# A change to a kernel

A Trainium2 kernel in raw Bass. Each change is traced through the code before it is run; then its result is given, and at the end why.

## The inputs

From the reference program:

~~~python
D_MODEL = 1024
BATCH = 1
SEQ = 1024
DEPTH = 1
CHUNK = 64
Q_BLOCK = 128
D_PLE = 256
D_MIX = D_MODEL
RET_WIDTH = D_MIX // 2
RET_HEADS = 4
RET_HEAD_DIM = RET_WIDTH // RET_HEADS
MLA_HEADS = 4
MLA_NOPE_DIM = 128
MLA_ROPE_DIM = 64
MLA_V_DIM = (D_MIX - RET_WIDTH) // MLA_HEADS
MLA_QK_DIM = MLA_NOPE_DIM + MLA_ROPE_DIM
Q_LORA = 256
KV_LORA = 128
D_FF = -(-8 * D_MODEL // (3 * 256)) * 256
ROPE_BASE = 10000.0
RMS_EPS = 1e-6
GN_EPS = 1e-5
IN_SIZES = (RET_WIDTH, RET_WIDTH, RET_WIDTH, RET_WIDTH, Q_LORA, KV_LORA, MLA_ROPE_DIM)
IN_COLS = sum(IN_SIZES)
IN_SPLITS = tuple(int(v) for v in np.cumsum(IN_SIZES)[:-1])
kernel_name = "hybrid_retention_mla_block"
_drawn_inputs = setup_inputs
def setup_inputs(seed: int = 0) -> dict:
    key = jax.random.key(seed)
    ks = jax.random.split(key, 20)
    f32 = jnp.float32
    def w(k, shape, fan_in):
        return jax.random.normal(k, shape, f32) * (fan_in ** -0.5)
    def gain(k, shape):
        return 1.0 + 0.02 * jax.random.normal(k, shape, f32)
    start = jax.random.randint(ks[2], (BATCH, 1), 0, 4096, dtype=jnp.int32)
    positions = (start + jnp.arange(SEQ, dtype=jnp.int32)[None, :]).astype(jnp.int32)
    return {
        "x": jax.random.normal(ks[0], (BATCH, SEQ, D_MODEL), f32),
        "p": jax.random.normal(ks[1], (DEPTH, BATCH, SEQ, D_PLE), f32),
        "positions": positions,
        "mix_norm_g": gain(ks[3], (DEPTH, D_MODEL)),
        "w_in": w(ks[4], (DEPTH, D_MODEL, IN_COLS), D_MODEL),
        "q_norm_g": gain(ks[5], (DEPTH, Q_LORA)),
        "w_uq": w(ks[6], (DEPTH, Q_LORA, MLA_HEADS * MLA_QK_DIM), Q_LORA),
        "kv_norm_g": gain(ks[7], (DEPTH, KV_LORA)),
        "w_ukv": w(ks[8], (DEPTH, KV_LORA, MLA_HEADS * (MLA_NOPE_DIM + MLA_V_DIM)), KV_LORA),
        "w_o": w(ks[9], (DEPTH, D_MIX, D_MODEL), D_MIX),
        "ffn_norm_g": gain(ks[10], (DEPTH, D_MODEL)),
        "w_ffn_gate": w(ks[11], (DEPTH, D_MODEL, D_FF), D_MODEL),
        "w_ffn_up": w(ks[12], (DEPTH, D_MODEL, D_FF), D_MODEL),
        "w_ffn_down": w(ks[13], (DEPTH, D_FF, D_MODEL), D_FF),
        "ple_norm_g": gain(ks[14], (DEPTH, D_MODEL)),
        "w_ple_gate": w(ks[15], (DEPTH, D_MODEL, D_MODEL), D_MODEL),
        "w_ple_proj": w(ks[16], (DEPTH, D_PLE, D_MODEL), D_PLE),
        "final_norm_g": gain(ks[17], (D_MODEL,)),
    }
def setup_inputs(seed=0):
    import zlib
    import numpy as np
    out = dict(_drawn_inputs(seed))
    spreads = {}
    factors = {'mix_norm_g': 3.549,
     'q_norm_g': 8.0,
     'kv_norm_g': 8.0,
     'ffn_norm_g': 4.538,
     'ple_norm_g': 8.0,
     'final_norm_g': 2.872}
    for name, (base, spread) in spreads.items():
        noise = np.random.default_rng([zlib.crc32(name.encode()), seed]).standard_normal(out[name].shape)
        drawn = base * np.exp(spread * noise) if base else spread * noise
        out[name] = __import__('jax').numpy.asarray(drawn.astype(out[name].dtype))
    for name, factor in factors.items():
        out[name] = (out[name] * factor).astype(out[name].dtype)
    return out
~~~

## The kernel

This version passes the check below. Parts that the changes do not touch are left out, as marked.

~~~python
from contextlib import ExitStack
import numpy as np
import concourse.bass as bass
from concourse import mybir
F32 = mybir.dt.float32
F32R = mybir.dt.float32r
I32 = mybir.dt.int32
U16 = mybir.dt.uint16
ALU = mybir.AluOpType
ACT = mybir.ActivationFunctionType
AXX = mybir.AxisListType.X
P = 128
S = 1024
D = 1024
T = S // P
# ... lines 16 to 57 left out
def build(nc, t_in, out):
    ctx = ExitStack()
    with ctx:
        def sb(name, shape, dt=F32):
            return ctx.enter_context(nc.sbuf_tensor(name, shape, dt))
        def sem(name):
            return ctx.enter_context(nc.semaphore(name))
        X = sb("X", [P, T * D])
# ... lines 66 to 72 left out
        GB = sb("GB", [P, D])
# ... lines 74 to 77 left out
        PIH = sb("PIH", [P, 1])
        GNE = sb("GNE", [P, 1])
        ST = sb("ST", [P, 128])
        GK = sb("GK", [P, 3 * K])
        PS = ctx.enter_context(nc.psum_tensor("PS", [P, 8, HALF], F32))
        ident = CST[:, C_IDENT:C_IDENT + P]
        X3 = X[:, :].rearrange("p (t n) -> p t n", t=T)
# ... lines 85 to 90 left out
        def tmp(a, n):
            return TMP[:, a:a + n]
        def bank(b, n=HALF):
            return PS[:, b, 0:n]
# ... lines 95 to 110 left out
        s_warm, w_even_hi, w_even_lo = sem("s_warm"), sem("w_even_hi"), sem("w_even_lo")
        s_x = [sem(f"s_x{i}") for i in range(4)]
# ... lines 113 to 121 left out
        def raw(m):
            return RAW[:, (m % 4) * 1024:(m % 4) * 1024 + 1024]
# ... lines 124 to 127 left out
        def split_hi(e, m, dst, src, more=0):
            arrived(e, m, more * 4)
            nc.scalar.copy(dst, src).then_inc(w_hi, 1)
        def split_lo(e, m, dst, hi, src, more=0):
# ... lines 132 to 143 left out
        def mixed_hi(gains, g, c, src, n=HALF):
# ... lines 145 to 148 left out
        def mixed_lo(gains, g, c, src, n=HALF):
# ... lines 150 to 154 left out
        def product(dst, tile, slot, n=HALF, before=None):
            tok = slice(tile * P, tile * P + P)
            for k in range(K):
                if before:
                    before(k)
                w_h, w_l = big(slot, 0, k, n), big(slot, 1, k, n)
                nc.tensor.matmul(dst, HTH[:, k, tok], w_h, start=(k == 0), stop=False)
                nc.tensor.matmul(dst, HTH[:, k, tok], w_l, start=False, stop=False)
                last = nc.tensor.matmul(dst, HTL[:, k, tok], w_h, start=False, stop=(k == K - 1))
            return last
# ... lines 165 to 186 left out
        def turned_hi(e, s, t):
            e.wait_ge(s.turned, t + 1)
            for j in range(2):
                src = bank(2 * (t % 2) + j).rearrange("p (k n) -> p k n", k=4)
                nc.scalar.copy(HTH[:, 4 * j:4 * j + 4, t * P:t * P + P], src).then_inc(s.hi, 1)
        def turned_lo(e, s, t):
            for j in range(2):
                e.wait_ge(s.hi, 2 * t + j + 1)
                src = bank(2 * (t % 2) + j).rearrange("p (k n) -> p k n", k=4)
# ... lines 196 to 247 left out
        def pool_setup(e):
            nc.gpsimd.memset(IDLE, 0.0).then_inc(s_setup, 1)
            nc.gpsimd.memset(NEGH[:, :], -0.5).then_inc(s_setup, 1)
            nc.gpsimd.memset(PIH[:, :], float(np.pi / 2)).then_inc(s_setup, 1)
            nc.gpsimd.memset(GNE[:, :], GN_EPS).then_inc(s_setup, 1)
            e.wait_ge(s_setup, 4)
        def pool_1(e):
            pool_setup(e)
            def latent_rstd(t):
# ... lines 257 to 262 left out
                nc.gpsimd.tensor_tensor(c, ST[:, 16 + 2 * t:18 + 2 * t], NEGH[:, 0:2], ALU.pow).then_inc(lat_rstd, 1)
# ... lines 264 to 268 left out
        def act_1(e):
            def squares(t):
                e.wait_ge(s_x[t % 4], 16 * (t // 4 + 1))
# ... lines 272 to 274 left out
            def high(t, k=0, n=K):
                e.wait_ge(s_e[t % 4], 16 * (t // 4 + 1))
                d = slice(t * P, t * P + P)
                nc.scalar.copy(HTH[:, k:k + n, d], rows_turned(t)[:, k:k + n]).then_inc(n_mix.hi, n // 4)
# ... lines 279 to 286 left out
            nc.scalar.activation(ST[:, 120:121], PIH[:, 0:1], ACT.Square).then_inc(s_warm, 1)
# ... lines 288 to 310 left out
        def latent_squares(e, t):
# ... lines 312 to 317 left out
            nc.scalar.activation(SINK_Q, b[:, 0:QL], ACT.Square, scale=r, accum_out=ST[:, 16 + 2 * t:17 + 2 * t]).then_inc(ckv_out, 1)
            nc.scalar.activation(SINK_KV, b[:, QL:QL + KVL], ACT.Square, scale=r,
                                 accum_out=ST[:, 17 + 2 * t:18 + 2 * t]).then_inc(ckv_out, 1)
# ... lines 321 to 343 left out
        def tables_act(e):
# ... lines 345 to 348 left out
            nc.scalar.activation(COS, turns, ACT.Sin, bias=PIH[:, 0:1], scale=-1.0).then_inc(s_sin, 1)
# ... lines 350 to 409 left out
        def pe_1(e):
# ... lines 411 to 416 left out
            for t in range(T):
                e.wait_ge(n_mix.lo, 2 * t + 2 if t else 1)
                product(bank(LAT_AT[t], MLA_IN), t, 1, MLA_IN, first if t == 0 else None).then_inc(lat_done, 1)
        z_proj, z_out = sem("z_proj"), sem("z_out")
# ... lines 421 to 430 left out
        NR = HEADS * T
# ... lines 432 to 459 left out
        def latents_turn(e, t):
# ... lines 461 to 465 left out
            if t in W_QK_AT:
                e.wait_ge(a_w_lo, W_QK_AT.index(t) + 1)
# ... lines 468 to 470 left out
        def latents_hi(e, t):
            if t == 0:
                e.wait_ge(z_proj, NR - T)
# ... lines 474 to 492 left out
        def latent_values(e, t):
            free, count = ((z_out, 2 * NR), (qk_out, NR))[t] if t < 2 else (b_v_out, t - 1)
# ... lines 495 to 497 left out
        def rotary_turn(e, t):
            free, count = ((r_probs, NR), (gn_rows, NR - 1), (r_state, states_before(NR)), (gn_rows, NR),
                           (b_qr, 1), (b_qr, 4), (b_ab, 14), (b_ab, 16))[t]
            e.wait_ge(b_qs, t + 1)
            e.wait_ge(free, count)
            for h in range(HEADS):
                last = nc.tensor.transpose(PS[:, TURN_BANK[t], h * P:h * P + P], QS[t % 2][:, h * P:h * P + P], ident)
            last.then_inc(b_turn, 1)
# ... lines 506 to 521 left out
        def rotary_high(e, t, engine):
# ... lines 523 to 525 left out
            elif t == 1:
# ... lines 527 to 536 left out
        def value_rows(e, t):
            e.wait_ge(b_v, t + 1)
            nc.scalar.copy(VALL[:, t], bank(VALUE_BANK[t])).then_inc(b_v_out, 1)
        def rotary_rows(e, t):
            e.wait_ge(b_turn, t + 1)
            nc.scalar.copy(QRA[:, :, t * P:t * P + P],
                           bank(TURN_BANK[t]).rearrange("p (h n) -> p h n", h=HEADS)).then_inc(b_qr, 1)
        def pe_2(e):
            e.wait_ge(s_ident, 16)
# ... lines 546 to 559 stand in the diff
                u = s - 1
                if 0 <= u < NR:
                    e.wait_ge(rot, 3 * u + 2)
                    if u:
                        e.wait_ge(qk_out, u)
                    nc.tensor.transpose(PS[:, B_T, 0:P], Z(u)[:, 0:P], ident)
                    nc.tensor.transpose(PS[:, B_T, P:2 * P], Z(u)[:, P:2 * P], ident).then_inc(qk_turned, 1)
# ... lines 567 to 597 left out
            rotary_turn(e, 0)
        def act_2(e):
            for s in range(NR + 1):
                if s - NR + T in W_QK_AT:
                    query_weights_hi(e, W_QK_AT.index(s - NR + T))
                if s < NR:
                    e.wait_ge(z_proj, s + 1)
# ... lines 605 to 607 left out
                    b = PS[:, 4 + s % 2]
# ... lines 609 to 614 left out
                if 0 <= u < NR:
# ... lines 616 to 619 left out
                    nc.scalar.copy(QKT[u % 2], bank(B_T, 2 * P)).then_inc(qk_out, 1)
                if s < NR - T and s % 2 == 0:
                    head, c = s // T, s % T // 2
                    if head:
                        e.wait_ge(z_proj, head * T)
                    arrived(e, M_RET + 4 + 4 * head + c)
                    e.wait_ge(s_rawb[c], 16 * (head + 2))
                    mixed_hi(GK, (head + 1) % 2, c, raw(c))
# ... lines 628 to 661 left out
        def dve_2(e):
            e.wait_ge(s_sin, 2)
            e.wait_ge(s_const, 16 * 5)
            for s in range(NR + 3):
                if s - NR + T in W_QK_AT:
                    query_weights_lo(e, W_QK_AT.index(s - NR + T))
# ... lines 668 to 698 left out
                if 0 <= u < NR:
                    e.wait_ge(r_okv, u + 1)
                    nc.vector.bn_stats(ST[:, 68:74], bank(B_O[u % 2], P)).then_inc(gn_stats, 1)
# ... lines 702 to 708 left out
                    elif carried(u):
                        nc.vector.tensor_copy(STATE, bank(B_KV, P)).then_inc(r_state, 1)
                    nc.vector.bn_aggr(ST[:, 64:66], ST[:, 68:74]).then_inc(gn_stats, 1)
# ... lines 712 to 716 left out
                    nc.vector.tensor_scalar(ON[u % 2], bank(B_O[u % 2], P), ST[:, 64:65], ST[:, 66:67],
                                            ALU.subtract, ALU.mult).then_inc(gn_rows, 1)
                if s < NR - T and s % 2 == 0:
                    head, c = s // T, s % T // 2
                    if head:
                        e.wait_ge(z_proj, head * T)
                    e.wait_ge(w_hi, M_RET + 4 + 4 * head + c + 1)
                    mixed_lo(GK, (head + 1) % 2, c, raw(c))
# ... lines 725 to 727 left out
        b_w, b_w_lo, b_v, b_v_out = sem("b_w"), sem("b_w_lo"), sem("b_v"), sem("b_v_out")
        b_q, b_ab, b_rot, b_qs, b_turn, b_qr = (sem("b_q"), sem("b_ab"), sem("b_rot"), sem("b_qs"),
                                                sem("b_turn"), sem("b_qr"))
        q_w, a_w, a_w_lo = sem("q_w"), sem("a_w"), sem("a_w_lo")
        b_qh, o_w_hi, o_w_lo = sem("b_qh"), sem("o_w_hi"), sem("o_w_lo")
        a_proj, a_hi, a_lo = sem("a_proj"), sem("a_hi"), sem("a_lo")
        a_scores, a_max, a_bias = sem("a_scores"), sem("a_max"), sem("a_bias")
# ... lines 735 to 740 stand in the diff
        WQ = [WF[:, WS + p * 1024:WS + p * 1024 + 1024].rearrange("p (h k n) -> p h k n", h=HEADS, k=2) for p in range(2)]
        WR = [WF[:, WS + 2048 + p * 1024:WS + 2560 + p * 1024].rearrange("p (k n) -> p k n", k=2) for p in range(2)]
        WV = [WF[:, WS + 2560 + p * 1024:WS + 3072 + p * 1024] for p in range(2)]
# ... lines 744 to 749 left out
        PT = [tmp(2048, 1024), tmp(3072, 1024)]
        VH = GB[:, :].rearrange("p (t n) -> p t n", t=T)
# ... lines 752 to 776 left out
        W_QK_AT = (3, 5)
        def query_weights(e, pair):
            if pair == 0:
                e.wait_ge(s_att, 64)
            e.wait_ge(lat_lo, W_QK_AT[pair])
            for i in range(2):
                for k in range(2):
                    last = nc.tensor.matmul(W_QK_BANK[:, i, k], RAWU[:, 2 * pair + i, k], RAWK[:, 2 * pair + i],
                                            start=True, stop=True)
            last.then_inc(q_w, 1)
        def query_weights_hi(e, pair):
            e.wait_ge(q_w, pair + 1)
            nc.scalar.copy(WQ[0][:, 2 * pair:2 * pair + 2], W_QK_BANK).then_inc(a_w, 1)
# ... lines 790 to 793 left out
        def latent_weights_hi(e, t):
            if t == 2:
                e.wait_ge(s_att, 64)
                nc.scalar.copy(WR[0], RAWR).then_inc(b_w, 1)
            if t == 4:
                nc.scalar.copy(WV[0], RAWV).then_inc(b_w, 1)
# ... lines 800 to 806 left out
        def act_3a(e):
            for t in range(2, T):
                if t < T - 1:
# ... lines 810 to 822 stand in the diff
        def dve_3a(e):
            for t in range(4, T - 1):
                rotary_products(e, t)
                rotary_low(e, t - 2)
# ... lines 827 to 838 stand in the diff
        def pe_3a(e):
            for t in range(4, T):
                latent_queries(e, t)
                latent_values(e, t)
                if t == T - 1:
                    e.wait_ge(b_qr, 2)
# ... lines 845 to 863 stand in the diff
            three(query_bank(h, b), [([WQ[x][:, h, k] for x in range(2)], [CT[y][:, k, blk] for y in range(2)])
                                     for k in range(2)]).then_inc(a_proj, 1)
        def queries_hi(e, h, b):
            e.wait_ge(a_proj, h * 2 + b + 1)
            blk = slice(b * HALF, (b + 1) * HALF)
            nc.scalar.copy(QT[h % 2][0][:, blk], query_bank(h, b)).then_inc(a_hi, 1)
        def queries_lo(e, h, b):
            e.wait_ge(a_hi, h * 2 + b + 1)
            blk = slice(b * HALF, (b + 1) * HALF)
            nc.vector.tensor_tensor(QT[h % 2][1][:, blk], query_bank(h, b), QT[h % 2][0][:, blk].bitcast(F32),
                                    ALU.subtract).then_inc(a_lo, 1)
# ... lines 875 to 877 left out
        def score_banks(t):
            nb, n = seen(t)
            return PS[:, SCORE_BANK[t]:SCORE_BANK[t] + nb, 0:n]
        def value_part(h, j):
            return VH[:, j] if h == HEADS - 1 else VALL[:, j, h * HD:(h + 1) * HD]
# ... lines 883 to 892 stand in the diff
            tok = slice(t * P, t * P + P)
            q_h, q_l = QT[h % 2]
            nb, width = seen(t)
            for c in range(nb):
                blk = slice(c * width, c * width + max(width, 2 * P))
                dst = bank(SCORE_BANK[t] + c, max(width, 2 * P))
                for i, (a, b) in enumerate(((q_h, KT[0]), (q_h, KT[1]), (q_l, KT[0]), (QRA[:, h], KR[0]), (QRA[:, h], KR[1]))):
                    last = nc.tensor.matmul(dst, a[:, tok], b[:, blk], start=(i == 0), stop=(i == 4))
            last.then_inc(a_scores, 1)
        def pe_turn(e, n):
            t = n % T
            e.wait_ge(a_prob, 2 * n + 2)
            e.wait_ge(a_pt, n)
            if n == 0:
# ... lines 907 to 912 stand in the diff
            if n == (HEADS - 1) * T:
# ... lines 914 to 930 stand in the diff
                    if h * T + m < NR:
                        pe_scores(e, h * T + m)
# ... lines 933 to 948 left out
        def out_weights_hi(e, h, i):
            e.wait_ge(s_att, h * 32 + 96)
            a = h * 1024 + 8192 + i * HALF
            nc.scalar.copy(WF[:, a:a + HALF], RAWO[:, i * HALF:(i + 1) * HALF]).then_inc(o_w_hi, 1)
# ... lines 953 to 957 left out
        def act_exp(e, n):
            t = n % T
            e.wait_ge(a_bias, n + 1)
            if n >= 2:
                e.wait_ge(a_turn, n - 1)
            nb, width = seen(t)
            dst = tmp((t % 2) * 1024, nb * width).rearrange("p (b n) -> p b n", b=nb)
            nc.scalar.activation(dst, score_banks(t), ACT.Exp, bias=ST[:, 76 + t % 2:77 + t % 2],
                                 scale=SCALE, accum_out=ST[:, 78 + t % 2:79 + t % 2]).then_inc(a_exp, 1)
        def act_out_hi(e, n):
            h, t = n // T, n % T
            e.wait_ge(a_pv, n + 1)
            nc.scalar.copy(HTH[:, h + 4, t * P:t * P + P], bank(6 + t % 2, P)).then_inc(a_o_hi, 1)
        def act_3b(e):
            e.wait_ge(r_done, NR)
            act_exp(e, 0)
            for n in range(NR):
# ... lines 975 to 983 left out
                    act_out_hi(e, n - 1)
                if last_head and t == T - 2:
# ... lines 986 to 997 stand in the diff
        def dve_biggest(e, n):
            t = n % T
            e.wait_ge(a_scores, n + 1)
            if n >= 2:
                e.wait_ge(a_exp, n - 1)
            src = score_banks(t)
            nb, width = seen(t)
            nc.vector.memset(src[0:CHUNK, nb - 1, width - CHUNK:width], MASKED).then_inc(a_max, 1)
            e.wait_ge(a_max, 2 * n + 1)
            nc.vector.tensor_reduce(ST[:, 74 + t % 2:75 + t % 2], src, mybir.AxisListType.XY if nb > 1 else AXX,
                                    ALU.max).then_inc(a_max, 1)
            e.wait_ge(a_max, 2 * n + 2)
            nc.vector.tensor_scalar(ST[:, 76 + t % 2:77 + t % 2], ST[:, 74 + t % 2:75 + t % 2], -SCALE, None,
# ... lines 1011 to 1017 left out
        def dve_divide(e, n):
            t = n % T
            e.wait_ge(a_exp, n + 1)
            nc.vector.reciprocal(ST[:, 80 + t % 2:81 + t % 2], ST[:, 78 + t % 2:79 + t % 2]).then_inc(a_prob, 1)
            e.wait_ge(a_prob, 2 * n + 1)
            p = tmp((t % 2) * 1024, (t + 1) * P)
            nc.vector.tensor_scalar(p, p, ST[:, 80 + t % 2:81 + t % 2], None, ALU.mult).then_inc(a_prob, 1)
        def dve_3b(e):
# ... lines 1026 to 1028 left out
            for n in range(NR):
# ... lines 1030 to 1035 left out
                if t in (0, 2) and not last_head:
                    queries_lo(e, h + 1, t // 2)
# ... lines 1038 to 1046 left out
        def pool_3b(e):
            e.wait_ge(b_v_out, T)
# ... lines 1049 to 1053 left out
        def pe_retention_turn(e, tiles):
            for t in tiles:
                if t >= 4:
                    e.wait_ge(rt_lo, t - 3)
                for k in range(4):
                    last = nc.tensor.transpose(PS[:, (t + 2) % 4, k * P:k * P + P], RET[:, t, k * P:k * P + P], ident)
                last.then_inc(rt_turned, 1)
        def act_retention_hi(e, tiles):
            for t in tiles:
                e.wait_ge(rt_turned, t + 1)
                nc.scalar.copy(HTH[:, 0:4, t * P:t * P + P],
# ... lines 1065 to 1083 left out
        d_hi, d_lo, f_down, f_added = sem("d_hi"), sem("d_lo"), sem("f_down"), sem("f_added")
# ... lines 1085 to 1128 left out
        def z_part(which, y, k, n=P):
# ... lines 1130 to 1141 left out
        def sp_4(e):
# ... lines 1143 to 1147 left out
            for t in range(4, T):
                e.dma_start(X3[:, t, :], t_in["x"][t * P:(t + 1) * P, :]).then_inc(s_x[t % 4], 16)
# ... lines 1150 to 1152 left out
            for t in range(4):
                e.dma_start(X3[:, t, :], t_in["x"][t * P:(t + 1) * P, :]).then_inc(s_x[t], 16)
            e.wait_ge(a_pv, NR)
            e.dma_start(GB[:, :], t_in["ffn_norm_g"].partition_broadcast(P)).then_inc(s_gain, 16)
# ... lines 1157 to 1167 left out
        def out_product(e, n):
# ... lines 1169 to 1174 left out
            if n == 1:
                e.wait_ge(a_pt, NR)
# ... lines 1177 to 1180 left out
            product(out_bank(n), t, 1 - half).then_inc(o_done, 1)
# ... lines 1182 to 1224 left out
        def ffn_squares(e, i):
# ... lines 1226 to 1229 left out
            nc.scalar.activation(HTH[:, :, t * P:t * P + P], X3[:, t, :].rearrange("p (k n) -> p k n", k=K), ACT.Square,
                                 accum_out=ST[:, 48 + i:49 + i]).then_inc(n_ffn.squares, 1)
        def rows_x(e, s, i, t, col):
            norm_rows(e, s, i, col, X3[:, t, :], tmp(2048 + (i % 2) * 1024, 1024))
        def add_x(e, src, t, lo, n, done):
            x = X3[:, t, lo:lo + n]
            nc.vector.tensor_tensor(x, x, src, ALU.add).then_inc(done, 1)
        def act_4(e):
            def b_hi(i):
# ... lines 1239 to 1241 left out
                if i % 2 == 0:
                    nc.scalar.copy(pair_cols("B11", 0, p), as_k(bank(0))).then_inc(f_b_hi, 1)
                    nc.scalar.copy(pair_cols("B21", 0, p), as_k(bank(1))).then_inc(f_b_hi, 1)
                    return
                if p < 3:
                    e.wait_ge(f_t_lo, 2 * p)
                    nc.scalar.copy(T_RAW3, bank(2)).then_inc(f_r12, 1)
                    nc.scalar.copy(pair_cols("B22", 0, p), as_k(bank(3))).then_inc(f_b_hi, 1)
                    nc.scalar.copy(pair_cols("B12", 0, p), as_k(bank(2))).then_inc(f_b_hi, 1)
                else:
                    nc.scalar.copy(pair_cols("B12", 0, p), as_k(bank(2))).then_inc(f_b_hi, 1)
                    nc.scalar.copy(pair_cols("B22", 0, p), as_k(bank(3))).then_inc(f_b_hi, 1)
                    e.wait_ge(f_t_lo, 2 * p)
                    e.wait_ge(f_b_lo, 4 * p + 3)
                    nc.scalar.copy(T_RAW3, bank(2)).then_inc(f_r12, 1)
            def t_hi(p):
                for n, name in ((2, "T2"), (4, "T3")):
                    e.wait_ge(f_t, 4 * p + n)
                    nc.scalar.copy(pair_cols(name, 0, p), as_k(t_raw(name, p))).then_inc(f_t_hi, 1)
# ... lines 1261 to 1265 left out
            for which in range(2):
                nc.scalar.copy(z_part(which, 0, 0, 1024), raw_gu(0, 1024 * which, 1024)).then_inc(f_w_hi, 3 + which)
# ... lines 1268 to 1283 left out
            for p in range(4):
                e.wait_ge(f_t, 4 * p + 1)
                e.wait_ge(f_prod, 3)
                nc.scalar.copy(pair_cols("T1", 0, p), as_k(t_raw("T1", p))).then_inc(f_t_hi, 1)
# ... lines 1288 to 1290 left out
            for p in range(4):
                e.wait_ge(f_prod, 7)
                nc.scalar.copy(pair_cols("T4", 0, p), as_k(t_raw("T4", p))).then_inc(f_t_hi, 1)
# ... lines 1294 to 1651 left out
        CHUNKS = 5
        STEPS = 7 * CHUNKS
# ... lines 1654 to 1704 left out
        def sp_moving(e, c, which):
            w = t_in["w_ffn_down"]
            for g in which:
                if c and g == 0:
                    e.wait_ge(r_t, 4 * c - 2)
                    e.wait_ge(d_lo, 7 * c - 4)
                if c and g == 1:
                    e.wait_ge(r_t, 4 * c)
                if c and g == 2:
                    e.wait_ge(d_lo, 7 * c - 1)
                if c and g == 3:
                    e.wait_ge(r_t, 4 * c - 1)
                    e.wait_ge(d_lo, 7 * c - 2)
                if c < CHUNKS:
                    odd, late = g % 2, g // 2
                    rows = w[c * 4 * P:(c + 1) * 4 * P].rearrange("(a b p) n -> b p a n", a=2, b=2)
                    e.dma_start(as_2(raw(g)), rows[odd, :, :, late * HALF:(late + 1) * HALF]).then_inc(s_raw[g], 16)
                elif g < 2:
                    e.wait_ge(s_rows, 48 * (PAIRS - 1) + 64)
                    ops = HID[1:3, PAIRS - 1] if g else HID[0:4:3, PAIRS - 1]
                    e.dma_start(as_2(raw(g)), ops.rearrange("o p n -> p o n")).then_inc(s_raw[g], 16)
                else:
                    r = NB - 2 + g - 2
                    e.dma_start(raw(g), w[r * P:(r + 1) * P, :]).then_inc(s_raw[g], 16)
        def moving_arrived(e, c, g):
            e.wait_ge(s_raw[g], RAW_BASE + 16 * (c + 1))
        def moving_sum(e, c, n):
            if n == 0:
                moving_arrived(e, c, 0)
                moving_arrived(e, c, 2)
                e.wait_ge(d_lo, 7 * c + 1)
                nc.gpsimd.tensor_tensor(raw(0), raw(2), raw(0), ALU.subtract).then_inc(r_t, 1)
            if n == 1:
                if c == 0:
                    e.wait_ge(s_row_sums, 64 * (PAIRS - 1))
                else:
                    e.wait_ge(d_lo, 7 * c)
                moving_arrived(e, c, 3)
                e.wait_ge(r_t, 4 * c + 1)
                nc.gpsimd.tensor_tensor(T_BUF, raw(3), raw(0), ALU.subtract).then_inc(r_t, 1)
            if n == 2:
                e.wait_ge(r_t, 4 * c + 1)
                nc.gpsimd.tensor_tensor(raw(2), raw(3), raw(2), ALU.subtract).then_inc(r_t, 1)
            if n == 3:
                moving_arrived(e, c, 1)
                e.wait_ge(d_lo, 7 * c + 4)
                e.wait_ge(r_t, 4 * c + 2)
                nc.gpsimd.tensor_tensor(T_BUF, raw(1), T_BUF, ALU.subtract).then_inc(r_t, 1)
        def ring_hi(e, u):
            c, q = u // 7, u % 7
            before = used_by(u)
            if before is None:
                e.wait_ge(f_prod, upto(NB - 1, FREED[u]))
            else:
                e.wait_ge(f_down, 4 * before + 4)
# ... lines 1760 to 1764 left out
            nc.scalar.copy(ring(u, 1, 0), as_2(moving_raw(u))).then_inc(d_hi, 1)
            done, count = rows_arrived(u)
            e.wait_ge(done, count)
            nc.scalar.copy(ring(u, 0, 0), as_2(rows_raw(u))).then_inc(d_hi, 1)
        def ring_lo(e, u):
            e.wait_ge(d_hi, 2 * u + 1)
            nc.vector.tensor_tensor(ring(u, 1, 1), as_2(moving_raw(u)), ring(u, 1, 0).bitcast(F32),
                                    ALU.subtract).then_inc(d_lo, 1)
# ... lines 1773 to 1776 left out
        def pe_step(e, s):
            q = s % 7
            e.wait_ge(d_lo, s + 1)
            e.wait_ge(r_alo, s + 1)
            before = same_banks(s)
            for p in range(4):
                if before >= 0:
                    e.wait_ge(f_added, 4 * before + p + 1)
# ... lines 1785 to 1809 left out
        def down_part(n, y, a=0, width=1024):
            c = 8192 + 2048 * n + 1024 * y + a
            return WF[:, c:c + width]
        def down_hi(e, n):
            moving_arrived(e, CHUNKS, n)
            e.wait_ge(f_down, 4 * (26 if n < 2 else 28) + 4)
            nc.scalar.copy(down_part(n, 0), raw(n)).then_inc(d_hi, 1)
        def down_lo(e, n):
            e.wait_ge(d_hi, 2 * STEPS + LAST_ORDER.index(n) + 1)
            nc.vector.tensor_tensor(down_part(n, 1), raw(n), down_part(n, 0).bitcast(F32),
                                    ALU.subtract).then_inc(d_lo, 1)
        def pe_down(e):
            e.wait_ge(d_lo, STEPS + 4)
# ... lines 1823 to 1837 left out
        def pe_5(e):
            for j in range(1, NB):
                pe_block(e, j)
            for s in range(STEPS):
                pe_step(e, s)
            pe_down(e)
        def act_5(e):
            for j in range(1, NB):
                act_block(e, j)
            for u in range(2, STEPS):
# ... lines 1848 to 1856 left out
        def dve_5(e):
# ... lines 1858 to 1861 left out
            for s in range(STEPS):
                add_step(e, s, 0)
                add_step(e, s, 1)
                if s + 3 < STEPS:
                    ring_lo(e, s + 3)
                elif s < STEPS - 1:
                    down_lo(e, LAST_ORDER[s + 3 - STEPS])
                add_step(e, s, 2)
                add_step(e, s, 3)
                if s == STEPS - 2:
                    down_lo(e, LAST_ORDER[2])
                    down_lo(e, LAST_ORDER[3])
        s_p, p_hi, p_lo = sem("s_p"), sem("p_hi"), sem("p_lo")
        e_hi, e_lo, g_kh, e_scaled = sem("e_hi"), sem("e_lo"), sem("g_kh"), sem("e_scaled")
# ... lines 1876 to 1882 stand in the diff
        LAST_SUM = ST[:, 84:85]
        GATE_AT = ((0, 4096), (12288, 0))
        SIG = [JUNK[:, 0:HALF], JUNK[:, HALF:2 * HALF]]
# ... lines 1886 to 1890 left out
        def piece_raw(z):
            return GB[:, :] if z < 6 else raw(z)
        def piece_hi(e, z):
# ... lines 1894 to 1902 left out
            if z < 6:
                nc.scalar.copy(WF[:, a:a + 1024], piece_raw(z)).then_inc(e_hi, 1)
# ... lines 1905 to 1926 left out
        def sp_piece(e, z):
            if z < 2:
                e.wait_ge(e_lo if z else r_alo, 1)
                e.dma_start(piece_raw(z), t_in["w_ple_proj"][z * P:(z + 1) * P, :]).then_inc(s_e[z % 4], 16)
                return
            if z < 6:
                e.wait_ge(e_lo, z)
            else:
                e.wait_ge(d_lo, STEPS + 4)
            half, c = (z - 2) // 4, (z - 2) % 4
            w = t_in["w_ple_gate"].rearrange("(k p) n -> p k n", p=P)
            e.dma_start(piece_raw(z).rearrange("p (k n) -> p k n", k=2),
                        w[:, 2 * c:2 * c + 2, half * HALF:(half + 1) * HALF]).then_inc(s_e[z % 4], 16)
        def sp_6(e):
# ... lines 1941 to 1950 stand in the diff
                e.wait_ge(n_out.normed, t + 1)
                e.dma_start(out[t * P:(t + 1) * P, :], raw(t)).then_inc(s_out[t % 4], 16)
# ... lines 1953 to 1959 stand in the diff
            if t:
                e.wait_ge(n_ple.squares, t)
# ... lines 1962 to 1987 stand in the diff
            e.wait_ge(x_joined, t + 1)
            for j in range(2):
                nc.scalar.copy(HTH[:, 4 * j:4 * j + 4, t * P:t * P + P], joined(j)).then_inc(n_ple.hi, 1)
        def joined_lo(e, t):
            d = slice(t * P, t * P + P)
            for j in range(2):
                e.wait_ge(n_ple.hi, 2 * t + j + 1)
                nc.vector.tensor_tensor(HTL[:, 4 * j:4 * j + 4, d], joined(j), HTH[:, 4 * j:4 * j + 4, d].bitcast(F32),
                                        ALU.subtract).then_inc(n_ple.lo, 1)
# ... lines 1997 to 2000 left out
        def act_6(e):
            def p_high(t):
# ... lines 2003 to 2005 left out
                nc.scalar.copy(p_part(t, 0), p_rows(t)).then_inc(p_hi, 1)
            def sigmoid(u):
# ... lines 2008 to 2011 left out
                    e.wait_ge(g_added, u - 1)
                nc.scalar.activation(SIG[u % 2], bank(4 + 2 * (u % 2)), ACT.Sigmoid,
# ... lines 2014 to 2025 stand in the diff
                if t >= 2:
                    squares_half(e, 0, t - 2)
# ... lines 2028 to 2041 left out
            for i in range(2):
# ... lines 2043 to 2045 left out
                nc.scalar.activation(SINK[:, 0:n], X3[:, T - 1, HALF + i * n:HALF + i * n + n], ACT.Square, scale=D ** -0.5,
                                     accum_out=LAST_SUM if i else ST[:, 112 + T - 1:112 + T]).then_inc(n_out.squares, 1)
            e.wait_ge(n_out.rstd, 2 * T + 2)
            e.wait_ge(g_last, 2)
            nc.scalar.activation(raw(T - 1)[:, HALF:D], raw(T - 1)[:, HALF:D], ACT.Copy,
                                 scale=rstd_of(96, T - 1)).then_inc(g_last, 1)
            e.wait_ge(g_last, 3)
            e.dma_start(out[(T - 1) * P:T * P, HALF:D], raw(T - 1)[:, HALF:D]).then_inc(s_out[3], 16)
        def squares_half(e, half, t):
# ... lines 2055 to 2059 left out
            nc.scalar.activation(SINK[:, 0:HALF], X3[:, t, half * HALF:(half + 1) * HALF], ACT.Square, scale=D ** -0.5,
                                 accum_out=ST[:, 96 + 16 * half + t:97 + 16 * half + t]).then_inc(n_out.squares, 1)
        def dve_6(e):
# ... lines 2063 to 2066 left out
            def gated(u):
# ... lines 2068 to 2071 left out
                x = X3[:, u % T, (u // T) * HALF:(u // T) * HALF + HALF]
                nc.vector.tensor_tensor(x, x, SIG[u % 2], ALU.add).then_inc(g_added, 1)
            def gated_last(i):
                n = HALF // 2
                sig = SIG[1][:, i * n:i * n + n]
                x = X3[:, T - 1, HALF + i * n:HALF + i * n + n]
# ... lines 2078 to 2080 left out
                nc.vector.tensor_tensor(sig, sig, bank(4 if i else 7, n), ALU.mult).then_inc(g_mul, 1)
                e.wait_ge(g_mul, 2 * T + i)
                nc.vector.tensor_tensor(x, x, sig, ALU.add).then_inc(g_added, 1)
# ... lines 2084 to 2095 stand in the diff
                if t == 6:
                    piece_lo(e, 6)
                    piece_lo(e, 7)
# ... lines 2099 to 2110 left out
            e.wait_ge(g_last, 1)
            nc.vector.tensor_scalar(raw(T - 1)[:, 0:HALF], raw(T - 1)[:, 0:HALF], rstd_of(96, T - 1), None,
                                    ALU.mult).then_inc(n_out.normed, 1)
# ... lines 2114 to 2120 stand in the diff
            if t == 0:
# ... lines 2122 to 2137 stand in the diff
            for t in range(T):
                c = ST[:, 96 + t:97 + t]
                e.wait_ge(n_out.squares, T + t + 1)
                nc.gpsimd.tensor_tensor(c, c, ST[:, 112 + t:113 + t], ALU.add).then_inc(n_out.rstd, 1)
# ... lines 2142 to 2262 left out
~~~

## The check

Each version is built for the chip and then run in the instruction-level simulator with its race detector on. The run must end, and the outputs must be finite and agree with the reference within bounds. A version can fail by a data race, a semaphore race, a deadlock, NaN or inf, wrong values, a read of memory that it has not written, or a refusal by the build. The simulator fills memory that was never written with NaN and refuses most reads of bytes that still belong to an earlier tile.

## Change 1, to the kernel above

~~~diff
--- before.py
+++ after.py
@@ -546,14 +546,16 @@
             for s in range(NR + 3):
                 if s < 5:
                     e.wait_ge(lat_rows, 3 * (1, 3, 4, 6, 7)[s])
-                if s - NR + T in W_QK_AT:
-                    query_weights(e, W_QK_AT.index(s - NR + T))
                 if s < NR:
                     if s % T == 0:
                         e.wait_ge(w_lo, M_RET + 4 * (s // T + 1))
                     if s >= 2:
                         e.wait_ge(z_out, 2 * (s - 1))
-                    product(bank(4 + s % 2), s % T, s // T % 2).then_inc(z_proj, 1)
+                    def amid(k):
+                        if k == 4:
+                            query_weights(e, W_QK_AT.index(s - NR + T))
+                    product(bank(4 + s % 2), s % T, s // T % 2,
+                            before=amid if s - NR + T in W_QK_AT else None).then_inc(z_proj, 1)
                 elif s == NR:
                     latent_queries(e, 0)
                     latent_values(e, 0)
@@ -735,6 +737,7 @@
         a_exp, a_prob, a_turn = sem("a_exp"), sem("a_prob"), sem("a_turn")
         a_pt, a_pv, a_o_hi, a_o_lo = sem("a_pt"), sem("a_pv"), sem("a_o_hi"), sem("a_o_lo")
         a_vh = sem("a_vh")
+        a_turn_left, a_pt_left = sem("a_turn_left"), sem("a_pt_left")
         rt_turned, rt_hi, rt_lo = sem("rt_turned"), sem("rt_hi"), sem("rt_lo")
         CT = [WF[:, 0:4096].rearrange("p (k n) -> p k n", k=4), WF[:, 4096:8192].rearrange("p (k n) -> p k n", k=4)]
         WS = 16384
@@ -810,13 +813,12 @@
                     rotary_high(e, t - 2, nc.scalar.copy)
                 if t >= 4:
                     rotary_rows(e, t - 4)
-                if t == T - 1:
-                    nc.scalar.activation(ST[:, 120:121], PIH[:, 0:1], ACT.Exp).then_inc(s_warm, 1)
                 value_rows(e, t)
                 if t == T - 1:
                     queries_hi(e, 0, 0)
             rotary_rows(e, T - 4)
             rotary_rows(e, T - 3)
+            nc.scalar.activation(ST[:, 120:121], PIH[:, 0:1], ACT.Exp).then_inc(s_warm, 1)
             queries_hi(e, 0, 1)
             rotary_rows(e, T - 2)
             rotary_rows(e, T - 1)
@@ -827,12 +829,12 @@
             rotary_high(e, T - 3, nc.vector.tensor_copy)
             rotary_low(e, T - 3)
             rotary_products(e, T - 1)
-            queries_lo(e, 0, 0)
             rotary_high(e, T - 2, nc.vector.tensor_copy)
             rotary_low(e, T - 2)
-            queries_lo(e, 0, 1)
+            queries_lo(e, 0, 0)
             rotary_high(e, T - 1, nc.vector.tensor_copy)
             rotary_low(e, T - 1)
+            queries_lo(e, 0, 1)
         def pool_3a(e):
             for t in range(4, T):
                 rotary_sums(e, t)
@@ -845,19 +847,17 @@
                     head_queries(e, 0, 0)
                 rotary_turn(e, t - 3)
             rotary_turn(e, T - 3)
-            e.wait_ge(b_qr, 3)
+            e.wait_ge(b_v_out, T - 1)
             head_queries(e, 0, 1)
             rotary_turn(e, T - 2)
-            rotary_turn(e, T - 1)
         def query_bank(h, b):
-            return bank(5 if h else 2 + b)
+            return bank(5 if h or b else 2)
         def head_queries(e, h, b):
             if h == 0:
                 e.wait_ge(a_w_lo, 2)
             elif b == 0:
                 e.wait_ge(a_pt, (h - 1) * T)
-                if h >= 2:
-                    e.wait_ge(a_scores, (h - 1) * T)
+                e.wait_ge(a_lo, h * 2)
             else:
                 e.wait_ge(a_lo, h * 2 + 1)
             blk = slice(b * HALF, (b + 1) * HALF)
@@ -883,10 +883,10 @@
         def pe_scores(e, n):
             h, t = n // T, n % T
             if h == 0:
-                e.wait_ge(b_qr, (1, 2, 3, 5, 5, 6, 7, 8)[t])
+                e.wait_ge(b_qr, (1, 3, 3, 5, 5, 6, 7, 8)[t])
             if n == 2:
                 e.wait_ge(b_v_out, T)
-            if t == 0 or t == 4 or n == 1:
+            if t in (0, 4):
                 e.wait_ge(a_lo, h * 2 + (1 if t == 0 else 2))
             if n >= 4:
                 e.wait_ge(a_exp, n - 2 if t in (2, 3, 4) else n - 1 if t != 1 else n - 2)
@@ -907,6 +907,8 @@
                 e.wait_ge(b_qr, 7)
             for j in range(t + 1):
                 last = nc.tensor.transpose(PS[:, 4 + j // 4, (j % 4) * P:(j % 4) * P + P], tmp((t % 2) * 1024 + j * P, P), ident)
+                if j == 3 and t >= 4:
+                    last.then_inc(a_turn_left, 1)
             last.then_inc(a_turn, 1)
         def pe_values(e, n):
             h, t = n // T, n % T
@@ -914,17 +916,24 @@
                 e.wait_ge(a_vh, 1)
             if n < 2:
                 e.wait_ge(b_qr, 7 + n)
-            e.wait_ge(a_pt, n + 1)
+            if t >= 4:
+                e.wait_ge(a_pt_left, 4 * h + t - 3)
+            else:
+                e.wait_ge(a_pt, n + 1)
             if n >= 2:
                 e.wait_ge(a_o_lo, n - 1)
             for j in range(t + 1):
+                if j == 4:
+                    e.wait_ge(a_pt, n + 1)
                 last = nc.tensor.matmul(bank(6 + t % 2, P), value_part(h, j), PT[t % 2][:, j * P:j * P + P], start=(j == 0),
                                         stop=(j == t))
             last.then_inc(a_pv, 1)
         AHEAD = ((3,), (4,), (), (5,), (6,), (7,), (8, 9), (10,))
         def pe_3b(e):
-            for n in range(3):
-                pe_scores(e, n)
+            pe_scores(e, 0)
+            pe_scores(e, 1)
+            rotary_turn(e, T - 1)
+            pe_scores(e, 2)
             for n in range(NR):
                 h, t = n // T, n % T
                 for m in AHEAD[t]:
@@ -986,12 +995,18 @@
                     act_retention_hi(e, [0])
                 if t in (4, 5):
                     out_weights_hi(e, h, t - 4)
-                e.wait_ge(a_turn, n + 1)
                 if n >= 2:
                     e.wait_ge(a_pv, n - 1)
-                width = (t + 1) * P
-                src = PS[:, 4:6, :].rearrange("p b n -> p (b n)")[:, 0:width]
-                nc.scalar.copy(PT[t % 2][:, 0:width], src).then_inc(a_pt, 1)
+                left = min(t + 1, 4) * P
+                right = (t + 1) * P - left
+                if right:
+                    e.wait_ge(a_turn_left, 4 * h + t - 3)
+                    nc.scalar.copy(PT[t % 2][:, 0:left], bank(4)).then_inc(a_pt_left, 1)
+                    e.wait_ge(a_turn, n + 1)
+                    nc.scalar.copy(PT[t % 2][:, left:left + right], bank(5, right)).then_inc(a_pt, 1)
+                else:
+                    e.wait_ge(a_turn, n + 1)
+                    nc.scalar.copy(PT[t % 2][:, 0:left], bank(4, left)).then_inc(a_pt, 1)
             act_retention_hi(e, (2, 3))
             act_out_hi(e, NR - 1)
             act_retention_hi(e, range(4, T))
@@ -1876,7 +1891,7 @@
         g_last = sem("g_last")
         x_halves, x_turned, x_joined = sem("x_halves"), sem("x_turned"), sem("x_joined")
         g_gate, g_done, g_sig, g_mul, g_added = sem("g_gate"), sem("g_done"), sem("g_sig"), sem("g_mul"), sem("g_added")
-        s_out = [sem(f"s_out{i}") for i in range(4)]
+        s_out, ROWS_IN = s_x, 16 * 4
         PW = 16384
         PIN = tmp(0, 2048).rearrange("p (k n) -> p k n", k=2)
         PTP = [WF[:, c:c + 2048].rearrange("p (k n) -> p k n", k=2) for c in (8192, 10240)]
@@ -1941,10 +1956,14 @@
             e.wait_ge(r_alo, STEPS)
             e.wait_ge(d_lo, STEPS)
             e.dma_start(PIN, t_in["p_turned"].rearrange("(k p) n -> p k n", p=P)).then_inc(s_p, 16)
-            for z in range(6, 10):
-                sp_piece(e, z)
+            sp_piece(e, 6)
+            sp_piece(e, 7)
             for t in range(T):
                 sp_x_turn(e, t)
+            e.wait_ge(x_turned, 16 * T)
+            sp_piece(e, 8)
+            e.wait_ge(x_joined, T)
+            sp_piece(e, 9)
             e.wait_ge(n_ple.lo, 2 * T)
             e.dma_start(GB[:, :], t_in["final_norm_g"].partition_broadcast(P)).then_inc(s_gain, 16)
             for t in range(T - 1):
@@ -1953,7 +1972,7 @@
             e.wait_ge(n_out.normed, T)
             e.dma_start(out[(T - 1) * P:T * P, 0:HALF], raw(T - 1)[:, 0:HALF]).then_inc(s_out[3], 16)
             for c in range(4):
-                e.wait_ge(s_out[c], 16 * T // 4 + (16 if c == 3 else 0))
+                e.wait_ge(s_out[c], ROWS_IN + 16 * T // 4 + (16 if c == 3 else 0))
         SINK = PS[:, 0:2, :].rearrange("p b n -> p (b n)")
         def ple_squares(e, t):
             e.wait_ge(f_added, N_DOWN + 2 * t + 2)
@@ -1962,26 +1981,30 @@
             norm_squares(e, n_ple, t, 48, X3[:, t, :], SINK)
         def words_of(x):
             return x.bitcast(U16).rearrange("p (n b) -> p b n", b=2)
-        HALVES, HALVES_T, JOINED = tmp(2048, 1024).bitcast(U16), tmp(3072, 1024).bitcast(U16), GB[:, :]
+        HALVES = [tmp(2048, 1024).bitcast(U16), raw(0).bitcast(U16)]
+        HALVES_T = [tmp(3072, 1024).bitcast(U16), raw(1).bitcast(U16)]
+        JOINED = GB[:, :]
         def x_split(e, t):
             if t == 0:
                 e.wait_ge(r_alo, STEPS)
+            elif t == 1:
+                e.wait_ge(d_lo, STEPS + 4)
             else:
-                e.wait_ge(x_turned, 16 * t)
+                e.wait_ge(x_turned, 16 * (t - 1))
             e.wait_ge(f_added, N_DOWN + 2 * t + 2)
-            nc.gpsimd.tensor_copy(HALVES.rearrange("p (b n) -> p b n", b=2), words_of(X3[:, t, :])).then_inc(x_halves, 1)
+            nc.gpsimd.tensor_copy(HALVES[t % 2].rearrange("p (b n) -> p b n", b=2), words_of(X3[:, t, :])).then_inc(x_halves, 1)
         def sp_x_turn(e, t):
             e.wait_ge(x_halves, t + 1)
-            if t:
-                e.wait_ge(x_joined, t)
-            e.dma_start_transpose(HALVES_T.rearrange("p (c n) -> p c n", n=P), HALVES).then_inc(x_turned, 16)
+            if t >= 2:
+                e.wait_ge(x_joined, t - 1)
+            e.dma_start_transpose(HALVES_T[t % 2].rearrange("p (c n) -> p c n", n=P), HALVES[t % 2]).then_inc(x_turned, 16)
         def x_join(e, t):
             e.wait_ge(x_turned, 16 * t + 16)
             if t:
                 e.wait_ge(n_ple.lo, 2 * t)
             else:
                 e.wait_ge(e_lo, 6)
-            nc.gpsimd.tensor_copy(words_of(JOINED), HALVES_T.rearrange("p (b n) -> p b n", b=2)).then_inc(x_joined, 1)
+            nc.gpsimd.tensor_copy(words_of(JOINED), HALVES_T[t % 2].rearrange("p (b n) -> p b n", b=2)).then_inc(x_joined, 1)
         def joined(j):
             return JOINED[:, j * HALF:(j + 1) * HALF].rearrange("p (k n) -> p k n", k=4)
         def joined_hi(e, t):
@@ -2014,12 +2037,11 @@
                                      scale=rstd_of(48, u % T)).then_inc(g_sig, 1)
             for t in range(T):
                 ple_squares(e, t)
-                if t in (5, 7):
-                    joined_hi(e, (t - 5) // 2)
-            joined_hi(e, 2)
+                if t in (4, 6):
+                    joined_hi(e, t // 2 - 2)
             for t in range(T):
                 p_high(t)
-                if 1 <= t <= 5:
+                if t <= 5:
                     joined_hi(e, t + 2)
                 if t >= 1:
                     sigmoid(t - 1)
@@ -2084,12 +2106,11 @@
             for t in range(T):
                 add_down(e, 2 * t)
                 add_down(e, 2 * t + 1)
-                if t in (5, 7):
-                    joined_lo(e, (t - 5) // 2)
-            joined_lo(e, 2)
+                if t in (4, 6):
+                    joined_lo(e, t // 2 - 2)
             for t in range(T):
                 p_low(t)
-                if 1 <= t <= 5:
+                if t <= 5:
                     joined_lo(e, t + 2)
                 if t >= 1:
                     gated(t - 1)
@@ -2114,7 +2135,7 @@
         def last_half(e, half):
             cols = slice(half * HALF, (half + 1) * HALF)
             if half == 0:
-                e.wait_ge(s_out[3], 16)
+                e.wait_ge(s_out[3], ROWS_IN + 16)
             e.wait_ge(g_added, 2 * T + 1 if half else 2 * T - 1)
             nc.vector.tensor_tensor(raw(T - 1)[:, cols], X3[:, T - 1, cols], GB[:, cols], ALU.mult).then_inc(g_last, 1)
         def out_rows(e, t):
@@ -2122,16 +2143,16 @@
                 e.wait_ge(s_gain, 32)
                 e.wait_ge(e_lo, 10)
             if t >= 4:
-                e.wait_ge(s_out[t % 4], 16)
+                e.wait_ge(s_out[t % 4], ROWS_IN + 16)
             e.wait_ge(n_out.rstd, 2 * t + 3)
             norm_rows(e, n_out, t, 96, X3[:, t, :], raw(t))
         def pool_6(e):
             x_split(e, 0)
             for t in range(T):
+                if t < T - 1:
+                    x_split(e, t + 1)
                 norm_rstd(e, n_ple, t, 48)
                 x_join(e, t)
-                if t < T - 1:
-                    x_split(e, t + 1)
             e.wait_ge(n_out.squares, T)
             nc.gpsimd.tensor_scalar(ST[:, 96:104], ST[:, 96:104], EPS, None, ALU.add).then_inc(n_out.rstd, 1)
             e.wait_ge(n_out.rstd, 1)
~~~

### Trace

1. Hunks in order.
 - pe_2: `query_weights` moves from before `product` to inside it at k == 4, for s = 27 and 29.
 - New semaphores `a_turn_left`, `a_pt_left`.
 - act_3a: the Exp warm-up moves down.
 - dve_3a: `queries_lo(e, 0, 0)` and `(e, 0, 1)` move later.
 - pe_3a: wait `b_qr` 3 becomes `b_v_out` T-1; `rotary_turn(T-1)` leaves; query (0,1) goes from bank 3 to bank 5; `a_scores` wait replaced by `a_lo`.
 - pe_scores: waits for n = 1 change.
 - pe_turn, pe_values, act_3b: the PT copy is split into bank 4 and bank 5 halves.
 - pe_3b: `rotary_turn(T-1)` arrives after score 1.
 - Phase 6: `s_out` becomes `s_x` with base 64; pieces 8 and 9 load later; HALVES and HALVES_T get two buffers, the second in raw(0), raw(1); x_split runs one tile ahead; the joined steps of tiles 0 and 1 move earlier.

2. Query weights inside the product. At s = 27, k = 4 the PE waits `lat_lo` 3, runs the start=True matmuls and increments `q_w`, then resumes k = 4..7. Would start=True clear the open sum's bits? Only if W_QK_BANK were bank 5. Its definition is left out. In the old order the product of the same s wrote bank 5 right after `q_w` with no wait for the ACT read, so a shared bank would already have lost the weights. ACT at s = 27 waits `q_w` first and `z_proj` 28 second, and the PE signals them in that order. `amid` is called within its own iteration, so `s` is current.

3. Phase 3a ordering. Could the moved `rotary_turn(7)` deadlock? ACT's `rotary_rows(T-1)` waits `b_turn` 8, which needs scores 0 and 1 issued. Score 0 needs `a_lo` 1: DVE after `rotary_low(T-2)`, with `a_hi` 1 from ACT's t = 7 trip. Score 1 needs `b_qr` 3, which ACT reaches in its loop. `queries_hi(0,1)` needs `a_proj` 2, from the PE after `b_v_out` 7, incremented in ACT's t = 6 trip. `rotary_high(7)` can delay `a_lo` 2, and that is first awaited at score 4, after the turn. No cycle.

4. Bank 5 for query (0,1). VALUE_BANK and SCORE_BANK are left out. `latent_values` frees tile 0 by `z_out` 2*NR and tile t by `b_v_out` t-1, so two banks alternate; the even one matching product 31's bank is bank 5, and `b_v_out` 7 covers tile 6's read. Next writers: `pe_turn` at n = 4, after score 4 waited `a_lo` 2; and `head_queries(1,0)`, which now waits `a_lo` 2. `pe_turn` at n = 0..3 stays in bank 4 (j//4 = 0). Score 1 no longer waits `a_lo` 2: it reads query tokens 128..255, in block 0, covered by `a_lo` 1 at score 0. The removed `a_scores` 8 at h = 2 is implied by `a_pt` 8, whose chain runs turn 7, exp 7, score 7.

5. PT split. At n = 4 the transpose j = 3 increments `a_turn_left` to 1 and j = 4 increments `a_turn` to 5: different instructions, so no double increment. ACT waits 4h + t - 3 = 1, copies bank 4 (512 columns), then waits `a_turn` 5 and copies bank 5. At n = 31: 4*3 + 7 - 3 = 13 + 3 = 16, and 4 per head over four heads gives 16. `pe_values` waits `a_pt_left` for j < 4 and `a_pt` n+1 at j = 4. `pe_turn(n)` overwrites bank 4 after `a_pt` n, signalled by the right copy, which follows the left copy on ACT; the Trainium skill's PSUM page states ScalarE's queue as strict FIFO. PT reuse keeps `a_pv` n-1. PE writing bank 5 beside ACT reading bank 4 is different banks.

6. `s_x` as `s_out`. Phase 1 puts two loads on each semaphore (squares waits up to 32) and sp_4 two more: 64 = ROWS_IN. Row t = 0 then gives 80, and rows t >= 4 wait 80 first. For c = 3: rows 3 and two halves of row 7, 64 + 48 = 112, and the final wait is 64 + 32 + 16 = 112. Counts agree.

7. Second buffers' memory. raw(0) is written by x_split(1) after `d_lo` STEPS+4, past all down_lo reads of raw. raw(1) is written by turn 1 after `x_halves` 2, hence after that wait. Piece 8 (raw(0)) waits `x_turned` 128; piece 9 (raw(1)) waits `x_joined` 8. Each view is 2048 u16 columns, the same size as before. Joined tiles run 0, 1 at t = 4, 6 and 2..7 at t = 0..5: all eight, in order.

8. Deadlock in pool_6: x_split(t+1) now precedes x_join(t). x_split(1) needs `f_added` of tile 1, done before DVE stops at joined_lo(0) at t = 4. x_split(2) needs `x_turned` 16 and tile 2's add, done before joined_lo(1) at t = 6. x_split(3) needs 32, and turn 1 needs only `x_halves` 2. This advances.

9. What meets the `x_turned` waits? Run the head. Pool: x_split(0) → `x_halves` 1. SP: turn 0 issued, `then_inc(x_turned, 16)`. Pool: x_split(1) waits only `d_lo` and `f_added` → `x_halves` 2. SP's turn 1 waits `x_halves` 2; `if t >= 2: e.wait_ge(x_joined, t - 1)` gives nothing at t = 1. So turn 1 is issued while turn 0 may be in flight, both incrementing the one `x_turned`.
 Pool's x_join(0) then waits `x_turned` 16 and reads HALVES_T[0]. Before, x_split(1) waited 16 and so kept one transpose outstanding.

10. Does the SP queue order the two? The skill's DMA page says completion is not FIFO per issuing engine, and that with two DMAs in flight on one semaphore a wait for the first 16 can pass on the other's partial increments, asking for one semaphore per in-flight slot. Nothing else printed orders turn 1's increments after x_join(0)'s wait. It recurs: turn 3 needs `x_halves` 4 and `x_joined` 2; x_split(3) waits `x_turned` 32, after which turn 2 can still be open when turn 3 starts, while x_join(2) waits 48. Elsewhere the kernel uses a set of four (`s_x`, `s_e`, `s_out`) for overlapping transfers; here a single counter serves two slots.

11. Could the data suffer as well? If the wait passes early, x_join(0) reads HALVES_T[0] before turn 0 has landed, and x_split(2) overwrites HALVES[0] under turn 0's read. Both follow from the ambiguous wait, so the semaphore is the root.

12. Weighing. The attention-side changes close on the printed lines, with bank tables unseen. The double buffering of the transposes leaves `x_turned` >= 16 reachable by increments of turn 0 or turn 1, on any schedule where x_split(1) finishes before turn 0. The forecast is a semaphore race on `x_turned`; the remaining doubt is whether the checker treats two transposes of one queue as ordered.

Verdict before the run: it fails with a semaphore race (chance of passing: 19 in 100).

### Result

The version failed with a semaphore race.

~~~text
SemaphoreRace: Pool (I-1764) waits for semaphore $247 x_turned >= 16, which can be met by SP (I-577) (incremented it to 16) and also by SP (I-579) (incremented it to 32): on hardware the wait may pass after either.
~~~

## Trying a fix

Steps 9 and 10 found it: the Pool wait I-1764, `x_turned` >= 16, is likely `x_join(0)`; SP's I-577 (to 16) and I-579 (to 32) match turns 0 and 1. The repair gives each buffer its own semaphore, recounting all four uses.

~~~diff
--- before.py
+++ after.py
@@ -1890,5 +1890,5 @@
         e_hi, e_lo, g_kh, e_scaled = sem("e_hi"), sem("e_lo"), sem("g_kh"), sem("e_scaled")
         g_last = sem("g_last")
-        x_halves, x_turned, x_joined = sem("x_halves"), sem("x_turned"), sem("x_joined")
+        x_halves, x_turned, x_joined = sem("x_halves"), [sem(f"x_turned{i}") for i in range(2)], sem("x_joined")
         g_gate, g_done, g_sig, g_mul, g_added = sem("g_gate"), sem("g_done"), sem("g_sig"), sem("g_mul"), sem("g_added")
         s_out, ROWS_IN = s_x, 16 * 4
@@ -1961,5 +1961,5 @@
             for t in range(T):
                 sp_x_turn(e, t)
-            e.wait_ge(x_turned, 16 * T)
+            e.wait_ge(x_turned[1], 16 * (T // 2))
             sp_piece(e, 8)
             e.wait_ge(x_joined, T)
@@ -1991,5 +1991,5 @@
                 e.wait_ge(d_lo, STEPS + 4)
             else:
-                e.wait_ge(x_turned, 16 * (t - 1))
+                e.wait_ge(x_turned[t % 2], 16 * (t // 2))
             e.wait_ge(f_added, N_DOWN + 2 * t + 2)
             nc.gpsimd.tensor_copy(HALVES[t % 2].rearrange("p (b n) -> p b n", b=2), words_of(X3[:, t, :])).then_inc(x_halves, 1)
@@ -1998,7 +1998,7 @@
             if t >= 2:
                 e.wait_ge(x_joined, t - 1)
-            e.dma_start_transpose(HALVES_T[t % 2].rearrange("p (c n) -> p c n", n=P), HALVES[t % 2]).then_inc(x_turned, 16)
+            e.dma_start_transpose(HALVES_T[t % 2].rearrange("p (c n) -> p c n", n=P), HALVES[t % 2]).then_inc(x_turned[t % 2], 16)
         def x_join(e, t):
-            e.wait_ge(x_turned, 16 * t + 16)
+            e.wait_ge(x_turned[t % 2], 16 * (t // 2) + 16)
             if t:
                 e.wait_ge(n_ple.lo, 2 * t)
~~~

Turn t+2, the next on the same semaphore, waits for `x_halves` t+3 and `x_joined` t+1, so it follows both Pool waits for turn t. Each parity ends at 64; piece 8 needs only the odd turns, which read raw(0). One semaphore is added, while the change freed four and added two. A hidden second fault, perhaps among `s_x` reused for output or the left-out bank tables, remains the main risk. Chance of passing: 83 in 100.

The patched version passed the check.

The run confirms that one semaphore per buffer cures the race in the simulator; the patched version was not run on a chip. Both Pool waits keep their place, recounted per buffer, and turn 1 may still overlap turn 0, so neither the second buffer nor the split one tile ahead is given up. On Pool only `x_join(0)` and `x_split(2)` wait for `x_turned` 16; the message does not say which of them I-1764 is, and the cause is the same for both. No printed line shows another counter with this slip; no edit was tested alone.

## Why change 1 failed

The deciding rule is in the Trainium skill's DMA page: the engines of a DMA finish independently, so with two DMAs in flight on one semaphore one's partial increments can fill the other's count. Before the change `x_split(1)` waited `x_turned` 16 and turn 1 waited `x_joined` 1, which comes after `x_join(0)`'s own wait for 16; either wait kept one transpose in flight. On a chip `x_join(0)` could then read `HALVES_T[0]` before it is complete (not run).

The trace in hindsight. The forecast was right, by the right cause. Step 9 decided it, by running the first two turns and finding that turn 1 has no wait on turn 0; step 10 supplied the rule that the queue does not order completion. Steps 3, 4 and 5 are loose. Step 4 says that tile t is freed by `b_v_out` t-1, but that holds from t = 2 on, and tile 1 waits `qk_out` NR; what it infers about the even tiles' bank is not touched by this. Step 3 calls score 4 the first wait for `a_lo` 2, but `head_queries(1, 0)` waits for it too; its call is left out, and no printed line makes it before the turn. Step 5 has the right copy signal `a_pt`, which holds for t >= 4; in smaller tiles the one copy signals it. The result settles step 12's doubt: the check does not take two transposes on one queue as ordered. Step 11's early read and overwrite follow from the waits for 16 on the shared counter, in `x_join(0)` and `x_split(2)`; in the patched version both wait on the even buffer's own counter. Steps 2 and 4 rested on left-out bank tables (`W_QK_BANK`, `VALUE_BANK`, `SCORE_BANK`); the patched version keeps those edits, so the check did not object to them there.

To carry over. When a change lets a DMA start earlier, as a doubled buffer does here, look at each wait that counts only the first of two transfers on one semaphore: the second's increments must be ordered after that wait or after the increments that it counts. Check whether a wait that the change removed used to give that order.
